# A change to a kernel

A Trainium2 kernel in raw Bass. Each change is traced through the code before it is run; then its result is given, and at the end why.

## The inputs

From the reference program:

~~~python
D_MODEL = 1024
BATCH = 1
SEQ = 256
DEPTH = 1
MIX_WIDTH = D_MODEL
SGU_GROUPS = 4
SGU_CH = D_MODEL // 8
SGU_WIDTH = SGU_GROUPS * SGU_CH
CHUNK = 128
DIFF_HEADS = 4
DIFF_QK_DIM = D_MODEL // 16
DIFF_V_DIM = 2 * DIFF_QK_DIM
DIFF_QK_WIDTH = DIFF_HEADS * 2 * DIFF_QK_DIM
DIFF_WIDTH = DIFF_HEADS * DIFF_V_DIM
Q_BLOCK = 128
IN_WIDTH = 2 * SGU_WIDTH + 2 * DIFF_QK_WIDTH + DIFF_WIDTH
MEM_LEN = 256
MEM_HEADS = 4
MEM_HEAD_DIM = D_MODEL // MEM_HEADS
MEM_WIDTH = MEM_HEADS * MEM_HEAD_DIM
N_GROUPS = 4
EXPERTS_PER_GROUP = 8
N_EXPERTS = N_GROUPS * EXPERTS_PER_GROUP
TOP_K = 2
D_EXPERT = D_MODEL // 2
EXPERT_BLOCK = 128
RMS_EPS = 1e-6
LN_EPS = 1e-5
N_MIXERS = 2
ATT_HEADS = 8
ATT_HEAD_DIM = D_MODEL // ATT_HEADS
MOBA_BLOCK = 256
MOBA_TOPK = 3
MOBA_QUERY_CHUNK = 32
MLSTM_HEADS = 8
MLSTM_DV = D_MODEL // MLSTM_HEADS
MLSTM_DQK = MLSTM_DV // 2
MLSTM_CHUNK = 64
GATE_SOFTCAP = 15.0
D_FF = 4 * D_MODEL
N_ATTN_LAYERS = (DEPTH + N_MIXERS - 1) // N_MIXERS
def setup_inputs(seed=0):
    out = dict(first_inputs(seed))
    for name, value in second_inputs(seed + 1).items():
        if name != "x":
            out[name + "_2"] = value
    return out
def setup_inputs(seed=0):
    import zlib
    import numpy as np
    out = dict(_drawn_inputs(seed))
    spreads = {}
    factors = {'sgu_ln_b': 3.914,
     'lambda_k1': 4.558,
     'lambda_q2': 4.616,
     'norm_xq': 2.844,
     'norm_mem': 3.618,
     'b_router_group': 50.016,
     'b_router_expert': 30.916,
     'norm_ffn': 3.055}
    for name, (base, spread) in spreads.items():
        noise = np.random.default_rng([zlib.crc32(name.encode()), seed]).standard_normal(out[name].shape)
        drawn = base * np.exp(spread * noise) if base else spread * noise
        out[name] = __import__('jax').numpy.asarray(drawn.astype(out[name].dtype))
    for name, factor in factors.items():
        out[name] = (out[name] * factor).astype(out[name].dtype)
    return out
~~~

## The kernel

This version passes the check below. Parts that the changes do not touch are left out, as marked.

~~~python
import math
import concourse.bass as bass
from concourse import mybir
# ... lines 4 to 9 stand in the diff
P = 128
PIECE = 4096
UNIT = PIECE // 2
RING = 9
SLOTS = 64
TILE = 8192
NEG = -1.0e30
RMS_EPS = 1e-6
LN_EPS = 1e-5
class Count:
    def __init__(self, nc, name, order):
        self.sem = nc.alloc_semaphore(name)
        self.value = {}
        self.made = 0
        for key in order:
            self.value[key] = len(self.value) + 1
    def at(self, key):
        return self.sem, self.value[key]
    def inc(self, key):
        self.made += 1
        assert self.value[key] == self.made, key
        return self.sem, 1
# ... lines 32 to 35 left out
    def inc(self):
        self.made += 1
        return self.sem, 1
    def last(self):
        return self.sem, self.made
class Banks:
    def __init__(self, nc, plan, prefix):
        turn, kept, self.bank = list(range(8)), {}, {}
# ... lines 44 to 59 left out
    def freed(self, name):
        return self.free[self.bank[name]].at(name)
    def inc(self, name):
        return self.free[self.bank[name]].sem, 1
    def before(self, name):
        sem, value = self.freed(name)
        return (sem, value - 1) if value > 1 else None
class Loads:
    def __init__(self, nc):
        self.nc, self.sems = nc, {}
    def inc(self, name):
        if name not in self.sems:
            self.sems[name] = self.nc.alloc_semaphore("load_" + name)
        return self.sems[name], 16
    def after(self, name, n):
        return self.inc(name)[0], 16 * n
# ... lines 76 to 82 stand in the diff
            nc.gpsimd.sem_inc(self.sems[name], self.AHEAD)
    def at(self, name, experts):
        return self.sems[name], experts + self.AHEAD
    def inc(self, name):
        return self.sems[name], 1
# ... lines 88 to 95 left out
s6a s6b t4 km2
# ... lines 97 to 106 stand in the diff
pT00@4 pT01@5 pT10@6 pT11@7 +v0.0 +v0.1 -v0.0 -v0.1 q0 k0 q1 s0 s1 k1 q2 t0 t1 s2 s3 k2 a0 a1
# ... lines 108 to 112 left out
def build_program(nc, a, out):
    _, S, D = a["x"].shape
    NH = S // P
    KC = D // P
    M = a["mem"].shape[1]
    GROUPS, CHUNK = a["sgu_b"].shape[1:]
# ... lines 119 to 122 left out
    NG = a["b_router_group"].shape[1]
    NE = a["b_router_expert"].shape[1]
# ... lines 125 to 132 left out
    JT = P // SLOTS
    NR = NG + NE
    ROOT_D = float(D) ** -0.5
    assert ROOT_D == 2.0 ** -5
    PE, DVE, SC, POOL, SP = nc.tensor, nc.vector, nc.scalar, nc.gpsimd, nc.sync
    at = -(-nc.sbuf_base // 32) * 32
    ring = nc.alloc_sbuf_tensor("ring", [P, RING * PIECE], F32)
    arena = [nc.alloc_sbuf_tensor(f"arena{i}", [P, 2048], F32) for i in range(7)]
    arena_at = at + RING * PIECE * 4
    def rounded(name, n, offset):
        return nc.alloc_sbuf_tensor_at(name, [P, n], F32R, offset=offset)
# ... lines 144 to 146 left out
    ident = nc.alloc_sbuf_tensor("ident", [P, P], F32)
    ones = nc.alloc_sbuf_tensor("ones", [P, P], F32)
    alibi = nc.alloc_sbuf_tensor("alibi", [P, S], F32)
    iota = nc.alloc_sbuf_tensor("iota", [P, P], F32)
    gains = nc.alloc_sbuf_tensor("gains", [P, 6, KC], F32)
    small = nc.alloc_sbuf_tensor("small", [P, 128], F32)
    pos = nc.alloc_sbuf_tensor("pos", [P, NH, NE + 1], F32)
    wts = nc.alloc_sbuf_tensor("wts", [P, NH, NE + 1], F32)
    spill_flag = nc.alloc_sbuf_tensor("spill_flag", [1, 1], I32)
    banks = [nc.alloc_psum_tensor(f"bank{i}", [P, 512], F32) for i in range(8)]
# ... lines 157 to 160 left out
    X, XN, XT = tok(arena[0]), tok(arena[1]), chunks(arena[2])
    LOW0, LOW1 = slot_at(5), slot_at(5) + TILE
    def pieces(*slots):
        return [ring[:, o:o + UNIT] for s_ in slots for o in (s_ * PIECE, s_ * PIECE + UNIT)]
    def weight_parts(name, offset):
# ... lines 166 to 171 stand in the diff
        return w.rearrange("(c p) n -> p c n", p=P)[:, :, 256 * i:256 * (i + 1)]
# ... lines 173 to 199 left out
    for i in range(NF):
# ... lines 201 to 214 stand in the diff
    lane2_sem = [nc.alloc_semaphore(f"second_lane{i}") for i in range(len(lanes2))]
    slot_sem = [nc.alloc_semaphore(f"expert_slot{i}") for i in range(RING)]
    high1 = Count(nc, "first_high", order1)
    split1 = Count(nc, "first_split", order1)
    unit1 = Count(nc, "first_multiplied", order1)
    early1 = Count(nc, "first_tokens0", [u for u in order1 if u[:2] in ("v.", "va", "ou", "vm", "om")])
# ... lines 221 to 224 left out
    bank1 = Banks(nc, FIRST_BANKS, "first_")
    consts = Count(nc, "constants", ("zero", "ones", "half", "ident", "dist", "alibi", "iota", "tri1", "tri", "rank"))
    squares = Count(nc, "squares", ("h0", "h1", "mem0", "mem1", "xq0", "xq1", "ffn0", "ffn1", "z0", "z1", "pre0", "pre1"))
# ... lines 228 to 234 stand in the diff
                   + [f"{t}{h}{c}" for t in ("xqT", "fT", "pT", "eT") for h in range(2) for c in range(2)])
    t_high = Count(nc, "turned_high", [f"{t}{h}{c}" for t in ("hT", "memT", "xqT", "pT", "eT") for h in range(2)
# ... lines 237 to 252 left out
    o_scaled = Count(nc, "o_scaled", (0, 1))
# ... lines 254 to 263 stand in the diff
    GAIN_NAMES = ("norm_mix", "norm_xq", "norm_mem", "norm_ffn", "norm_mix_pre_2", "norm_ffn_pre_2")
    vv = arena[5][:, 0:1024].rearrange("p (h n) -> p h n", h=NH)
    sgu_raw = arena[6][:, 0:512].rearrange("p (g s) -> p g s", g=GROUPS)
# ... lines 267 to 275 left out
    memT = [chunks(rounded("memT_high", 2048, arena_at + 2 * TILE)), chunks(rounded("memT_low", 2048, LOW0))]
    mixedT = [chunks(rounded("mixed_high", 2048, arena_at + 6 * TILE)), chunks(rounded("mixed_low", 2048, LOW1))]
    xqT = [chunks(rounded("xqT_high", 2048, arena_at + 4 * TILE)), chunks(rounded("xqT_low", 2048, LOW1))]
    omT = [chunks(rounded("omT_high", 2048, arena_at + 2 * TILE)), chunks(rounded("omT_low", 2048, LOW0))]
# ... lines 280 to 286 left out
    memX, kmT = tok(arena[3]), chunks(arena[3])
# ... lines 288 to 303 left out
    def stat(tag, h):
        return small[:, {"h": 16, "mem": 88, "xq": 16, "ffn": 16, "pre": 20}[tag] + (1 if tag == "pre" else 2) * h:][:, 0:1]
    def flat(t):
        return t.rearrange("p c t -> p (c t)")
    R = arena[3]
    def tile3(at_, n):
        return R[:, at_:at_ + NH * n].rearrange("p (h n) -> p h n", h=NH)
    wr = R[:, 0:KC * NR].rearrange("p (c n) -> p c n", c=KC)
    rb = R[:, 320:320 + NR]
    tri = R[:, 384:512]
    rank = R[:, 512:544]
    logits = tile3(560, NR)
    lg = logits[:, :, 0:NG]
    top, gate_g = tile3(640, 1), tile3(642, 1)
    eg, hot_g = tile3(656, NG), tile3(664, NG)
    el = tile3(688, EPG)
    tmp = tile3(704, NE)
# ... lines 321 to 327 stand in the diff
        return banks[plan.bank[name]]
    def three(o, lhs, rhs, start, stop):
        (lh, ll), (rh, rl) = lhs, rhs
        PE.matmul(o, lh, rh, start=start, stop=False, skip_group_check=True)
        PE.matmul(o, lh, rl, start=False, stop=False, skip_group_check=True)
        return PE.matmul(o, ll, rh, start=False, stop=stop, skip_group_check=True)
    def features(u, plan, split, unit, parts, buffer, x, ready=()):
        PE.wait_ge(*split.at(u))
        w = [t[:, :].rearrange("p (c n) -> p c n", c=KC) for t in parts[buffer[0][u]]]
        bank = open_bank(plan, u)
# ... lines 338 to 344 left out
    def rows(u, plan, split, unit, early, parts, buffer, x, into, first_row, n_rows, closing, ready=None,
             halves=(0, 1)):
        PE.wait_ge(*split.at(u))
        w = [t[:, :].rearrange("p (c n) -> p c n", c=n_rows) for t in parts[buffer[0][u]]]
        for h in halves:
            if ready:
                PE.wait_ge(*ready[h])
            for j, name in enumerate(into[h]):
                for c in range(n_rows):
                    f = first_row + c
# ... lines 355 to 364 stand in the diff
                bank = open_bank(plan, f"{tag}{h}{c4}")
                for c in range(4):
                    last = PE.transpose(bank[:, c * P:(c + 1) * P], s[:, h, 4 * c4 + c, :], ident[:, :])
                last.then_inc(*turned.inc(f"{count_tag or tag}{h}{c4}"))
    def round_high(u, order, lanes, lane_sem, parts, buffer, high, unit):
# ... lines 370 to 374 left out
    def evacuate(plan, name, dst, scale=1.0, func=None):
        SC.activation(dst, banks[plan.bank[name]][:, :], func or ACT.Copy, scale=scale).then_inc(*plan.inc(name))
    def turned_highs(plan, tag, h, dst, gain, count_tag=None):
        for c4 in range(2):
            name = f"{count_tag or tag}{h}{c4}"
            SC.wait_ge(*turned.at(name))
            for c in range(4):
                k = 4 * c4 + c
                last = SC.activation(dst[:, k, h * P:(h + 1) * P],
                                     banks[plan.bank[f"{tag}{h}{c4}"]][:, c * P:(c + 1) * P], ACT.Copy,
                                     scale=gains[:, gain, k:k + 1])
            last.then_inc(*t_high.inc(name))
    def square_sum(src, dump, name, s):
        SC.activation(dump, src, ACT.Square, scale=ROOT_D, accum_out=s).then_inc(*squares.inc(name))
    def scale_half(tag, h, dst, src):
        SC.wait_ge(*rstd.at(f"{tag}{h}"))
        SC.activation(dst[:, h, 512:1024], src[:, h, 512:1024], ACT.Copy, scale=stat(tag, h)).then_inc(*rows_s.inc(f"{tag}{h}"))
# ... lines 392 to 396 left out
    def turned_lows(plan, tag, h, dst, gain, count_tag=None):
        high, low = dst
# ... lines 399 to 407 left out
    def mean_and_scale(tag, h, dst, src):
        name, r = f"{tag}{h}", stat(tag, h)
        DVE.wait_ge(*squares.at(name))
        DVE.tensor_scalar(r, r, RMS_EPS, None, ALU.add).then_inc(*meansq.inc(name))
        DVE.wait_ge(*rstd.at(name))
        DVE.tensor_scalar(dst[:, h, 0:512], src[:, h, 0:512], r, None, ALU.mult).then_inc(*rows_v.inc(name))
# ... lines 414 to 459 left out
    def first_gpsimd():
        POOL.memset(ident[:, :], 0.0).then_inc(*consts.inc("zero"))
        POOL.memset(ones[:, :], 1.0).then_inc(*consts.inc("ones"))
        POOL.memset(minus_half, -0.5).then_inc(*consts.inc("half"))
        POOL.wait_ge(*consts.at("zero"))
        POOL.affine_select(out=ident[:, :], in_=ident[:, :], compare_op=ALU.not_equal, fill=1.0, base=0,
                           pattern=[[-1, P]], channel_multiplier=1).then_inc(*consts.inc("ident"))
        POOL.iota(alibi[:, :], pattern=[[1, S]], base=-P, channel_multiplier=-1,
                  allow_small_or_imprecise_dtypes=True).then_inc(*consts.inc("dist"))
# ... lines 469 to 475 stand in the diff
        rsqrt("sgu", var)
        for n in range(NH):
            POOL.wait_ge(*vnorm.at(n))
            if n == 0:
                POOL.wait_ge(*loads.after("sgu", 4))
            POOL.tensor_tensor(v[:, n, :], v[:, n, :], bc[:, 0:512], ALU.mult).then_inc(*vgain.inc(f"m{n}"))
            POOL.wait_ge(*vgain.at(f"m{n}"))
            POOL.tensor_tensor(v[:, n, :], v[:, n, :], bc[:, 512:1024], ALU.add).then_inc(*vgain.inc(n))
        POOL.wait_ge(*bank1.freed("sguw"))
        POOL.affine_select(out=sgu_wT, in_=sgu_wT, compare_op=ALU.is_ge, fill=0.0, base=0,
                           pattern=[[0, GROUPS], [1, P]], channel_multiplier=-1).then_inc(*masked.inc("sguw"))
# ... lines 487 to 493 left out
        POOL.memset(tri, 1.0).then_inc(*consts.inc("tri1"))
        POOL.wait_ge(*consts.at("tri1"))
        POOL.affine_select(out=tri, in_=tri, compare_op=ALU.is_gt, fill=0.0, base=0, pattern=[[1, P]],
                           channel_multiplier=-1).then_inc(*consts.inc("tri"))
        POOL.iota(rank, pattern=[[-1, NE]], base=NE, channel_multiplier=0,
                  allow_small_or_imprecise_dtypes=True).then_inc(*consts.inc("rank"))
        rsqrt("ffn0", stat("ffn", 0))
        rsqrt("ffn1", stat("ffn", 1))
# ... lines 502 to 516 stand in the diff
        def diff_scores(u):
# ... lines 518 to 556 left out
        def o_turn(qb):
# ... lines 558 to 561 left out
            last.then_inc(*turned.inc(f"oT{qb}"))
        def mem_scores(h):
            PE.wait_ge(*bank1.freed(f"qm{h}"))
            bank = open_bank(bank1, f"ms{h}")
            for qb in range(NH):
                for c in range(2):
# ... lines 568 to 573 stand in the diff
            for kb in range(M // P):
                for qb in range(NH):
                    o = kb * S + qb * P
                    last = PE.transpose(bank[:, o:o + P], scratch(h)[:, qb * M + kb * P:qb * M + (kb + 1) * P],
                                        ident[:, :])
            last.then_inc(*probs_turned.inc(f"m{h}"))
        def mem_apply(h):
            pT = scratch(h).rearrange("p (k q) -> p k q", q=S)
            PE.wait_ge(*bank1.freed(f"mt{h}"))
            if h % 2 == 0:
                PE.wait_ge(*bank1.freed(f"vm{h // 2}.0"))
                PE.wait_ge(*bank1.freed(f"vm{h // 2}.1"))
            bank = open_bank(bank1, f"mo{h}")
            for c in range(2):
                for kb in range(M // P):
                    o = h * MHD + c * P
                    last = PE.matmul(bank[:, c * S:(c + 1) * S], vm[:, kb, o:o + P], pT[:, kb, :],
                                     start=kb == 0, stop=kb == M // P - 1)
            last.then_inc(*applied.inc(f"m{h}"))
# ... lines 593 to 602 left out
        bank = open_bank(bank1, "sguw")
# ... lines 604 to 616 left out
        diff_scores(3)
# ... lines 618 to 624 stand in the diff
            diff_apply(u - 3)
            if u == 4:
                for h in range(NH):
                    PE.wait_ge(*bank1.freed(f"memT{h}0"))
                    PE.wait_ge(*bank1.freed(f"memT{h}1"))
# ... lines 630 to 640 left out
        for unit in (2, 3):
# ... lines 642 to 648 left out
        PE.wait_ge(*bank1.freed("xqT00"))
        PE.wait_ge(*bank1.freed("xqT01"))
        f("qm0", xqT, ("xqT10", "xqT11"))
        f("qm1", xqT)
# ... lines 653 to 700 stand in the diff
            round_high(u, order1, lanes1, lane1_sem, parts1, buffer1, high1, unit1)
        def feature_out(u, dst, scale=1.0, func=None):
            SC.wait_ge(*unit1.at(u))
            evacuate(bank1, u, dst, scale, func)
# ... lines 705 to 732 left out
        def mem_turn_out(h):
            SC.wait_ge(*probs_turned.at(f"m{h}"))
            evacuate(bank1, f"mt{h}", scratch(h))
        def mem_out(h):
            SC.wait_ge(*applied.at(f"m{h}"))
            if h == 0:
                SC.wait_ge(*unit1.at("vm1.1"))
            SC.activation(flat(omT[0][:, 2 * h:2 * h + 2, :]), banks[bank1.bank[f"mo{h}"]][:, :],
                          ACT.Copy).then_inc(*head_high.inc(f"m{h}"))
# ... lines 742 to 811 left out
        for qb in range(NH):
            SC.wait_ge(*turned.at(f"oT{qb}"))
            SC.activation(mixedT[0][:, 4:8, qb * P:(qb + 1) * P],
                          banks[bank1.bank[f"oT{qb}"]][:, :].rearrange("p (h t) -> p h t", t=P), ACT.Copy,
                          scale=small[:, 1:2]).then_inc(*o_high.inc(qb))
# ... lines 817 to 826 left out
        SC.wait_ge(*turned.at("oT1"))
        SC.wait_ge(*early1.at("vm0.1"))
        evacuate(bank1, "vm0.0", vm[:, 0, 0:512])
        SC.wait_ge(*unit1.at("vm0.1"))
        evacuate(bank1, "vm0.1", vm[:, 1, 0:512])
        high("qm0")
        turned_highs(bank1, "xqT", 0, xqT[0], G_XQ)
        turned_highs(bank1, "xqT", 1, xqT[0], G_XQ)
# ... lines 835 to 884 stand in the diff
        SC.activation(e2, e2, ACT.Exp).then_inc(*chosen_exp.inc("expert"))
    def first_vector():
        def low(u):
            take_low(u, order1, lanes1, parts1, buffer1, high1, split1)
# ... lines 889 to 930 left out
        def mem_soft_a(h):
            s_ps = banks[bank1.bank[f"ms{h}"]][:, :].rearrange("p (q k) -> p q k", q=NH)
            st = stats(h)
            DVE.wait_ge(*scored.at(f"m{h}"))
            DVE.tensor_reduce(st[:, 0:2], s_ps, AX, ALU.max).then_inc(*own_v.inc())
            DVE.wait_ge(*own_v.last())
            DVE.tensor_scalar(st[:, 2:4], st[:, 0:2], -MSCALE, None, ALU.mult).then_inc(*negmax.inc(f"m{h}"))
        def mem_soft_b(h):
            sc = scratch(h).rearrange("p (q k) -> p q k", q=NH)
            st = stats(h)
            DVE.wait_ge(*bank1.freed(f"ms{h}"))
            DVE.reciprocal(st[:, 6:8], st[:, 4:6]).then_inc(*own_v.inc())
            DVE.wait_ge(*own_v.last())
            DVE.tensor_tensor(sc, sc, st[:, 6:8].unsqueeze(2).to_broadcast([P, NH, M]),
                              ALU.mult).then_inc(*softened.inc(f"m{h}"))
        def mem_low(h):
            DVE.wait_ge(*head_high.at(f"m{h}"))
# ... lines 948 to 960 stand in the diff
        turned_lows(bank1, "hT", 0, hT, G_MIX)
# ... lines 962 to 1033 left out
        for qb in range(NH):
            DVE.wait_ge(*o_high.at(qb))
            o = slice(qb * P, (qb + 1) * P)
            DVE.scalar_tensor_tensor(
                out=mixedT[1][:, 4:8, o], in0=banks[bank1.bank[f"oT{qb}"]][:, :].rearrange("p (h t) -> p h t", t=P),
                scalar=small[:, 1:2], in1=mixedT[0][:, 4:8, o].bitcast(F32), op0=ALU.mult,
                op1=ALU.subtract).then_inc(*bank1.inc(f"oT{qb}"))
# ... lines 1041 to 1047 stand in the diff
        low("qm0")
        turned_lows(bank1, "xqT", 0, xqT, G_XQ)
# ... lines 1050 to 1082 stand in the diff
            return ap.to_broadcast([P, NH, n])
        def first_max_a(hot, top_, src, n):
            DVE.wait_ge(*own_v.last())
            DVE.tensor_reduce(top_, src, AX, ALU.max).then_inc(*own_v.inc())
        def first_max_b(hot, top_, src, n):
            DVE.tensor_tensor(hot, src, wide(top_, n), ALU.is_equal).then_inc(*own_v.inc())
        def first_max_c(hot, n):
            DVE.tensor_tensor(hot, hot, rank[:, 0:n].unsqueeze(1).to_broadcast([P, NH, n]), ALU.mult).then_inc(*own_v.inc())
# ... lines 1091 to 1093 left out
        def first_max_d(hot, n):
            DVE.tensor_tensor(hot, hot, wide(best, n), ALU.is_equal).then_inc(*own_v.inc())
            DVE.wait_ge(*own_v.last())
        def over_groups(dst, sel, h):
            return DVE.tensor_tensor(dst.rearrange("p (g e) -> p g e", g=NG),
                                     sel[:, h, :].unsqueeze(1).to_broadcast([P, NG, EPG]),
# ... lines 1100 to 1109 stand in the diff
        first_max_b(hot_g, top, lg, NG)
# ... lines 1111 to 1114 left out
        DVE.tensor_reduce(gate_g, eg, AX, ALU.add).then_inc(*own_v.inc())
# ... lines 1116 to 1130 left out
        DVE.scalar_tensor_tensor(out=el2, in0=hot1, scalar=-3.0e38, in1=el, op0=ALU.mult, op1=ALU.add).then_inc(*own_v.inc())
# ... lines 1132 to 1144 left out
        over_groups(assigned[:, 1, :], asel, 1).then_inc(*chosen.inc("assigned"))
# ... lines 1146 to 1153 left out
        DVE.tensor_tensor(wsel, wsel, el2, ALU.add).then_inc(*own_v.inc())
        DVE.wait_ge(*own_v.last())
        over_groups(wts[:, 0, 0:NE], wsel, 0).then_inc(*own_v.inc())
        over_groups(wts[:, 1, 0:NE], wsel, 1).then_inc(*own_v.inc())
# ... lines 1158 to 1172 stand in the diff
    first_scalar()
# ... lines 1174 to 1179 left out
    XTE = arena[4][:, 512:1024]
    SILU = arena[4][:, 1024:1024 + DE // JT]
# ... lines 1182 to 1188 stand in the diff
    SP_IOTA = arena[6][:, 1024:1024 + P]
    hn = XN.rearrange("t h (c p) -> t h c p", p=P)
# ... lines 1191 to 1194 left out
    def gather(q, n, j):
# ... lines 1196 to 1202 left out
        last.then_inc(*q.inc("gathered"))
    def turn_rows(q, n, j, hidden_read):
# ... lines 1205 to 1210 stand in the diff
            last = PE.transpose(MISC[:, h * P:(h + 1) * P], ROUTE[:, j, h, :], ident[:, :])
        last.then_inc(*q.inc("turned"))
    def gate_up(q, n, w):
        PE.wait_ge(*q.at("xT", n + 1))
        PE.wait_ge(*q.at("hidden", n))
# ... lines 1216 to 1260 left out
    def hiddenT_out(q, n):
        SC.wait_ge(*q.at("hidden_turned", n + 1))
        SC.wait_ge(*q.at("down", n))
        SC.activation(HT[:, 0:HCH * P], MISC[:, 256:256 + HCH * P], ACT.Copy).then_inc(*q.inc("hiddenT"))
    def y_high_out(q, n, j):
# ... lines 1266 to 1268 left out
        SC.activation(YS[0][:, :], DN[:, 0:NY], ACT.Copy, scale=SLOT_WEIGHT[:, j:j + 1]).then_inc(*q.inc("y_high"))
# ... lines 1270 to 1280 stand in the diff
            g = gain_ffn[:, c::CPT].unsqueeze(2).to_broadcast([P, JT, SLOTS])
            last = DVE.tensor_tensor(XTE[:, c * P:(c + 1) * P].rearrange("p (t s) -> p t s", t=JT),
                                     GATH[:, c * P:(c + 1) * P].rearrange("p (t s) -> p t s", t=JT), g, ALU.mult)
        last.then_inc(*q.inc("xT"))
    def routeT_out(q, n, j, scattered):
        DVE.wait_ge(*q.at("turned", n + 1))
# ... lines 1287 to 1293 left out
        DVE.tensor_tensor(HID, GU[:, DE // JT:NGU], SILU, ALU.mult).then_inc(*q.inc("hidden"))
    def y_low_out(q, n, j):
        DVE.wait_ge(*q.at("y_high", n + 1))
        DVE.scalar_tensor_tensor(out=YS[1][:, :], in0=DN[:, 0:NY], scalar=SLOT_WEIGHT[:, j:j + 1],
                                 in1=YS[0][:, :].bitcast(F32), op0=ALU.mult, op1=ALU.subtract).then_inc(*q.inc("y"))
# ... lines 1299 to 1301 left out
        for i, src in enumerate((w_gate, w_up)):
# ... lines 1303 to 1332 left out
    def vector_step(n, n0, more=True):
# ... lines 1334 to 1337 left out
        if more:
            routeT_out(q, n + 1, (j + 1) % 3, n - 1)
# ... lines 1340 to 1354 stand in the diff
    tensor_begin()
# ... lines 1356 to 1371 left out
    tensor_step(NE - 1, NE - 1, 0, more=False)
    scalar_step(NE - 1, NE - 1, more=False)
# ... lines 1374 to 1380 stand in the diff
    sq = Handoffs(nc, "spill_")
# ... lines 1382 to 1411 left out
        for engine in engines:
# ... lines 1413 to 1424 left out
        for engine in engines:
# ... lines 1426 to 1478 left out
    def second_tensor():
        def f(u, x, ready=()):
            features(u, bank2, split2, unit2, parts2, buffer2, x, ready)
        def r(u, x, into, first_row, n_rows, closing, ready=None, halves=(0, 1)):
            rows(u, bank2, split2, unit2, early2, parts2, buffer2, x, into, first_row, n_rows, closing, ready, halves)
        def out_rows(tag, x, unit, of, halves=(0, 1)):
            into = [[f"{tag}.{h}.{j}" for j in range(2)] for h in range(NH)]
            if unit == 0:
                for h in halves:
                    for j in range(2):
                        open_bank(bank2, f"{tag}.{h}.{j}")
            r(f"{tag}{unit}", x, into, 2 * unit, 2, unit == of - 1, halves=halves)
# ... lines 1491 to 1580 left out
    def second_scalar():
        def high(u):
            round_high(u, order2, lanes2, lane2_sem, parts2, buffer2, high2, unit2)
        def part_squares(tag, h, names):
            s = small[:, 16 + 2 * h:18 + 2 * h]
            for j in range(2):
                SC.activation(tok(arena[2])[:, h, 512 * j:512 * (j + 1)], banks[bank2.bank[names[j]]][:, :], ACT.Square,
                              scale=ROOT_D, accum_out=s[:, j:j + 1]).then_inc(*part_sq.inc(f"{tag}{h}{j}"))
        QSCALE = float(DH2) ** -0.5
        def feature_out(u, dst, scale=1.0):
# ... lines 1591 to 1700 left out
        def low(u):
            take_low(u, order2, lanes2, parts2, buffer2, high2, split2)
# ... lines 1703 to 1877 left out
~~~

## The check

Each version is built for the chip and then run in the instruction-level simulator with its race detector on. The run must end, and the outputs must be finite and agree with the reference within bounds. A version can fail by a data race, a semaphore race, a deadlock, NaN or inf, wrong values, a read of memory that it has not written, or a refusal by the build. The simulator fills memory that was never written with NaN and refuses most reads of bytes that still belong to an earlier tile.

## Change 1, to the kernel above

~~~diff
--- before.py
+++ after.py
@@ -4,6 +4,7 @@
 F32 = mybir.dt.float32
 I32 = mybir.dt.int32
 F32R = mybir.dt.float32r
+BF16 = mybir.dt.bfloat16
 ALU = mybir.AluOpType
 ACT = mybir.ActivationFunctionType
 AX = mybir.AxisListType.X
@@ -76,7 +77,7 @@
 class Handoffs:
     AHEAD = 3
     def __init__(self, nc, prefix):
-        names = ("built", "gathered", "rows", "turned", "xT", "routeT", "gate_up", "silu", "hidden",
+        names = ("built", "route", "gathered", "rows", "turned", "xT", "routeT", "gate_up", "silu", "hidden",
                  "hidden_turned", "hiddenT", "down", "slot_weight", "y_high", "y", "scattered")
         self.sems = {name: nc.alloc_semaphore(prefix + name) for name in names}
         for name in names:
@@ -97,10 +98,10 @@
 s7a s7b t5 km3
 t6 +out.0.0@0 +out.0.1@1 +out.1.0@2 +out.1.1@3 t7
 -O0 -O1 oT0 oT1 -out.0.0 -out.0.1 -out.1.0 -out.1.1
-+vm0.0 +vm0.1 -vm0.0 -vm0.1 xqT00 xqT01 xqT10 xqT11 +vm1.0 +vm1.1 qm0 qm1
-ms0 qm2 ms1 qm3 ms2 mt0 -vm1.0 -vm1.1 ms3 mt1 mo0 mt2 mo1
-+om.0.0@0 +om.0.1@1 +om.1.0@2 +om.1.1@3 mt3 mo2 mo3 -om.0.0 -om.0.1 -om.1.0 -om.1.1
-fT00@4 fT01@5 fT10@6 fT11@7 logits@4 +acc0@0 +acc1@1 +acc2@2 +acc3@3 ranks@5
++vm0.0 +vm0.1 -vm0.0 -vm0.1 xqT00 xqT01 xqT10 xqT11 +vm1.0@4 +vm1.1@5 qm0 qm1
+ms0 qm2 mt0 ms1 qm3 mo0 mt1 ms2 mo1@7 ms3@6 +om.0.0@0 +om.0.1@1 +om.1.0@2 +om.1.1@3 -vm1.0 -vm1.1
+mt2@4 mt3@5 mo2@6 mo3@7 fT00@4 fT01@5 logT0@6 fT10@4 fT11@5 logits@6 logT1@7
+-om.0.0 -om.0.1 -om.1.0 -om.1.1 +acc0@0 +acc1@1 +acc2@2 +acc3@3 ranks@5
 """
 SECOND_BANKS = """
 +z0@0 +z1@1 +z2@2 +z3@3 -z0 -z1 -z2 -z3
@@ -166,6 +167,7 @@
         return [[rounded(f"{name}_{part}{i}", UNIT, offset + (2 * i + k) * TILE)
                  for k, part in enumerate(("high", "low"))] for i in range(2)]
     lanes1, parts1 = pieces(0, 1, 2, 6, 7, 8), weight_parts("w1", slot_at(3))
+    parts1.append([rounded("w1_high2", UNIT, arena_at + 4 * TILE), rounded("w1_low2", UNIT, LOW1)])
     lanes2, parts2 = pieces(3, 4, 5, 6), weight_parts("w2", slot_at(0))
     parts2.append([rounded(f"w2_{part}2", UNIT, slot_at(7) + k * TILE) for k, part in enumerate(("high", "low"))])
     def columns(w, i):
@@ -201,14 +203,14 @@
         second[f"y{i}"] = row_pair(w_down2, i)
     order1, order2 = list(first), list(second)
     w_gate, w_up = a["w_gate"], a["w_up"]
-    def buffers(order, alone=()):
+    def buffers(order, alone):
         of, before, held, turn = {}, {}, {}, 0
         for u in order:
             b = 2 if u in alone else turn % 2
             turn += u not in alone
-            of[u], before[u], held[b] = b, held.get(b), u
+            of[u], before[u], held[b] = b, alone.get(u, held.get(b)), u
         return of, before
-    buffer1, buffer2 = buffers(order1), buffers(order2, ("o3",))
+    buffer1, buffer2 = buffers(order1, {"om3": "qm3"}), buffers(order2, {"o3": None})
     w_down = a["w_down"][0].rearrange("e (c p) n -> e p c n", p=P)
     loads = Loads(nc)
     lane1_sem = [nc.alloc_semaphore(f"first_lane{i}") for i in range(len(lanes1))]
@@ -228,7 +230,7 @@
     meansq = Count(nc, "mean_square", ("h0", "h1", "sgu", "mem0", "mem1", "o0", "o1", "xq0", "xq1", "ffn0", "ffn1", "z0",
                                        "p0", "z1", "p1", "a0", "a1", "pre0", "pre1", "y0", "y1"))
     rstd = Count(nc, "rstd", list(meansq.value))
-    rows_v = Count(nc, "scaled_rows_v", ("h0", "h1", "mem0", "mem1", "xq0", "xq1", "ffn0", "ffn1", "p0", "p1", "pre0", "pre1"))
+    rows_v = Count(nc, "scaled_rows_v", ("h0", "h1", "mem0", "mem1", "xq0", "xq1", "p0", "p1", "pre0", "pre1"))
     rows_s = Count(nc, "scaled_rows_s", ("h0", "h1", "mem0", "mem1", "xq0", "xq1", "ffn0", "ffn1", "x0", "x1", "pre0", "pre1"))
     turned = Count(nc, "turned", [f"{t}{h}{c}" for t in ("hT",) for h in range(2) for c in range(2)] + ["sguw"]
                    + [f"memT{h}{c}" for h in range(2) for c in range(2)] + ["oT0", "oT1"]
@@ -254,10 +256,11 @@
     o_high = Count(nc, "o_high", (0, 1))
     lam_done = Count(nc, "lambda", ("sums", "minus", "neg", "subln"))
     lam_exp = Count(nc, "lambda_exp", ("exp",))
-    logits_mm = Count(nc, "logits_multiplied", ("logits", "ranks", "acc"))
+    logits_mm = Count(nc, "logits_multiplied", ("turned0", "logits0", "turned1", "logits1", "ranks"))
+    rank_parts = Count(nc, "rank_parts", ("ones", "tri"))
     chosen = Count(nc, "chosen", ("top", "m12", "den", "assigned"))
     chosen_exp = Count(nc, "chosen_exp", ("group", "expert"))
-    routed = Count(nc, "routed", ("routed",))
+    spill_known = Count(nc, "spill_known", ("flag",))
     own_v = Chain(nc, "vector_steps")
     own_s = Chain(nc, "scalar_steps")
     G_MIX, G_XQ, G_MEM, G_FFN, G_PRE2, G_FFN2 = range(6)
@@ -321,7 +324,11 @@
     m1, m2, e2, den, best = [tile3(768 + 2 * i, 1) for i in range(5)]
     hot1, hot2, el2 = tile3(784, EPG), tile3(800, EPG), tile3(816, EPG)
     wsel, asel = tile3(832, EPG), tile3(848, EPG)
-    assigned = tile3(864, NE)
+    logT = R[0:NR, 928:928 + NH * P].rearrange("p (h t) -> p h t", h=NH)
+    def half_words(name, at_, n):
+        return nc.alloc_sbuf_tensor_at(name, [P, n], BF16, offset=arena_at + 3 * TILE + 4 * at_)[:, :]
+    tri16, ones16 = half_words("tri16", 1184, P), half_words("ones16", 1248, P)
+    assigned = half_words("assigned", 1312, NH * NE).rearrange("p (h n) -> p h n", h=NH)
     def open_bank(plan, name):
         if before := plan.before(name):
             PE.wait_ge(*before)
@@ -355,10 +362,9 @@
                     last = three(banks[plan.bank[name]][:, :], [t[:, f, h * P:(h + 1) * P] for t in x],
                                  [t[:, c, 512 * j:512 * (j + 1)] for t in w], f == 0, closing and c == n_rows - 1)
             last.then_inc(*(early.inc(u) if h == 0 else unit.inc(u)))
-    def turn(plan, tag, ready, count_tag=None):
-        src = {"memT": memX}.get(tag, XN)
+    def turn(plan, tag, ready, count_tag=None, src=XN, halves=(0, 1)):
         s = src.rearrange("t h (c p) -> t h c p", p=P)
-        for h in range(NH):
+        for h in halves:
             for r in ready[h]:
                 PE.wait_ge(*r)
             for c4 in range(2):
@@ -469,7 +475,7 @@
         POOL.wait_ge(*consts.at("dist"))
         POOL.affine_select(out=alibi[:, :], in_=alibi[:, :], compare_op=ALU.is_ge, fill=NEG, base=P,
                            pattern=[[-1, S]], channel_multiplier=1).then_inc(*consts.inc("alibi"))
-        POOL.iota(iota[:, :].rearrange("p (j s) -> p j s", j=JT), pattern=[[0, JT], [1, SLOTS]], base=0,
+        POOL.iota(iota[:, :].rearrange("p (j s) -> p j s", j=JT), pattern=[[0, JT], [1, SLOTS]], base=1,
                   channel_multiplier=0, allow_small_or_imprecise_dtypes=True).then_inc(*consts.inc("iota"))
         rsqrt("h0", stat("h", 0))
         rsqrt("h1", stat("h", 1))
@@ -502,15 +508,15 @@
     def first_tensor():
         def f(u, x, ready=()):
             features(u, bank1, split1, unit1, parts1, buffer1, x, ready)
-        def r(u, x, into, first_row, n_rows, closing, ready=None):
-            rows(u, bank1, split1, unit1, early1, parts1, buffer1, x, into, first_row, n_rows, closing, ready)
-        def out_rows(tag, x, unit, ready=None):
+        def r(u, x, into, first_row, n_rows, closing, ready=None, halves=(0, 1)):
+            rows(u, bank1, split1, unit1, early1, parts1, buffer1, x, into, first_row, n_rows, closing, ready, halves)
+        def out_rows(tag, x, unit, ready=None, halves=(0, 1)):
             into = [[f"{tag}.{h}.{j}" for j in range(2)] for h in range(NH)]
             if unit == 0:
                 for h in range(NH):
                     for j in range(2):
                         open_bank(bank1, f"{tag}.{h}.{j}")
-            r(f"{tag}{unit}", x, into, 2 * unit, 2, unit == 3, ready)
+            r(f"{tag}{unit}", x, into, 2 * unit, 2, unit == 3, ready, halves)
         def open_pair(tag):
             for h in range(NH):
                 open_bank(bank1, f"{tag}.{h}")
@@ -568,6 +574,18 @@
                     last = PE.matmul(bank[:, qb * M:(qb + 1) * M], qmT[:, 2 * h + c, qb * P:(qb + 1) * P],
                                      kmT[:, 2 * h + c, :], start=c == 0, stop=c == 1)
             last.then_inc(*scored.inc(f"m{h}"))
+        def logits_turned(h):
+            PE.wait_ge(*bank1.freed(f"fT{h}0"))
+            PE.wait_ge(*bank1.freed(f"fT{h}1"))
+            bank = open_bank(bank1, f"logT{h}")
+            for k in range(KC):
+                last = PE.matmul(bank[0:NR, 0:P], wr[:, k, :], XT[:, k, h * P:(h + 1) * P], start=k == 0,
+                                 stop=k == KC - 1)
+            last.then_inc(*logits_mm.inc(f"turned{h}"))
+        def logits_of(h):
+            bank = open_bank(bank1, "logits") if h == 0 else banks[bank1.bank["logits"]]
+            PE.wait_ge(*bank1.freed(f"logT{h}"))
+            PE.transpose(bank[:, 64 * h:64 * h + NR], logT[:, h, :], ident[0:NR, 0:NR]).then_inc(*logits_mm.inc(f"logits{h}"))
         def mem_turn(h):
             PE.wait_ge(*softened.at(f"m{h}"))
             bank = open_bank(bank1, f"mt{h}")
@@ -618,7 +636,7 @@
         diff_turn(1)
         diff_apply(0)
         f("k1", hT)
-        turn(bank1, "memT", [(rows_v.at(f"mem{h}"), rows_s.at(f"mem{h}")) for h in range(NH)])
+        turn(bank1, "memT", [(rows_v.at(f"mem{h}"), rows_s.at(f"mem{h}")) for h in range(NH)], src=memX)
         for u in range(4, 8):
             diff_scores(u)
             diff_turn(u - 2)
@@ -653,48 +671,50 @@
         PE.wait_ge(*bank1.freed("km3"))
         mem_scores(0)
         f("qm2", xqT)
+        mem_turn(0)
         mem_scores(1)
         f("qm3", xqT)
+        mem_apply(0)
+        mem_turn(1)
         mem_scores(2)
-        mem_turn(0)
         r("vm1.1", memT, [["vm1.0"], ["vm1.1"]], 4, 4, True)
+        mem_apply(1)
         mem_scores(3)
-        mem_turn(1)
-        mem_apply(0)
+        PE.wait_ge(*bank1.freed("mo0"))
+        out_rows("om", omT, 0)
         mem_turn(2)
-        mem_apply(1)
+        mem_turn(3)
         PE.wait_ge(*bank1.freed("mo1"))
-        out_rows("om", omT, 0)
-        mem_turn(3)
+        out_rows("om", omT, 1)
         mem_apply(2)
         mem_apply(3)
-        out_rows("om", omT, 1)
+        PE.wait_ge(*bank1.freed("mo2"))
+        out_rows("om", omT, 2, halves=(0,))
         PE.wait_ge(*bank1.freed("mo3"))
-        out_rows("om", omT, 2)
-        out_rows("om", omT, 3)
-        turn(bank1, "fT", [(rows_v.at(f"ffn{h}"), rows_s.at(f"ffn{h}")) for h in range(NH)])
+        out_rows("om", omT, 3, halves=(0,))
+        out_rows("om", omT, 2, halves=(1,))
+        x2 = [(bank1.freed(f"om.{h}.0"), bank1.freed(f"om.{h}.1")) for h in range(NH)]
+        turn(bank1, "fT", x2, src=X, halves=(0,))
+        out_rows("om", omT, 3, halves=(1,))
         PE.wait_ge(*loads.after("router", 3))
-        bank = open_bank(bank1, "logits")
-        for h in range(NH):
-            PE.wait_ge(*bank1.freed(f"fT{h}0"))
-            PE.wait_ge(*bank1.freed(f"fT{h}1"))
-            for k in range(KC):
-                last = PE.matmul(bank[:, h * 64:h * 64 + NR], XT[:, k, h * P:(h + 1) * P], wr[:, k, :],
-                                 start=k == 0, stop=k == KC - 1)
-        last.then_inc(*logits_mm.inc("logits"))
+        logits_turned(0)
+        turn(bank1, "fT", x2, src=X, halves=(1,))
+        logits_of(0)
+        logits_turned(1)
+        logits_of(1)
         for h in range(NH):
             for j in range(2):
                 acc = open_bank(bank1, f"acc{2 * h + j}")
                 last = PE.matmul(acc[:, :], ident[:, :], X[:, h, 512 * j:512 * (j + 1)], start=True, stop=True,
                                  skip_group_check=True)
         PE.wait_ge(*chosen.at("assigned"))
-        PE.wait_ge(*consts.at("tri"))
+        PE.wait_ge(*rank_parts.at("tri"))
         bank = open_bank(bank1, "ranks")
-        PE.matmul(bank[:, 0:NE], tri, assigned[:, 0, :], start=True, stop=True)
-        PE.matmul(bank[:, NE:2 * NE], tri, assigned[:, 1, :], start=True, stop=False)
-        PE.matmul(bank[:, NE:2 * NE], ones[:, :], assigned[:, 0, :], start=False, stop=True)
-        PE.matmul(bank[:, 2 * NE:3 * NE], ones[:, :], assigned[:, 0, :], start=True, stop=False)
-        PE.matmul(bank[:, 2 * NE:3 * NE], ones[:, :], assigned[:, 1, :], start=False,
+        PE.matmul(bank[:, 0:NE], tri16, assigned[:, 0, :], start=True, stop=True)
+        PE.matmul(bank[:, NE:2 * NE], tri16, assigned[:, 1, :], start=True, stop=False)
+        PE.matmul(bank[:, NE:2 * NE], ones16, assigned[:, 0, :], start=False, stop=True)
+        PE.matmul(bank[:, 2 * NE:3 * NE], ones16, assigned[:, 0, :], start=True, stop=False)
+        PE.matmul(bank[:, 2 * NE:3 * NE], ones16, assigned[:, 1, :], start=False,
                   stop=True).then_inc(*logits_mm.inc("ranks"))
     def first_scalar():
         def high(u):
@@ -835,50 +855,60 @@
         high("qm1")
         feature_out("qm0", flat(qmT[:, 0:2, :]))
         high("qm2")
+        high("qm3")
         feature_out("qm1", flat(qmT[:, 2:4, :]))
-        high("qm3")
         SC.wait_ge(*turned.at("xqT11"))
         mem_exp(0)
+        high("vm1.1")
+        mem_turn_out(0)
         feature_out("qm2", flat(qmT[:, 4:6, :]))
         mem_exp(1)
-        high("vm1.1")
+        high("om0")
+        mem_turn_out(1)
+        mem_out(0)
         feature_out("qm3", flat(qmT[:, 6:8, :]))
-        mem_turn_out(0)
         mem_exp(2)
-        high("om0")
+        high("om1")
         SC.wait_ge(*early1.at("vm1.1"))
         evacuate(bank1, "vm1.0", vm[:, 0, 512:1024])
         SC.wait_ge(*unit1.at("vm1.1"))
         evacuate(bank1, "vm1.1", vm[:, 1, 512:1024])
-        mem_turn_out(1)
-        mem_out(0)
+        mem_out(1)
         mem_exp(3)
-        high("om1")
+        high("om2")
         mem_turn_out(2)
-        mem_out(1)
         mem_turn_out(3)
+        high("om3")
         mem_out(2)
-        high("om2")
         mem_out(3)
-        high("om3")
         SC.dma_start(wr, a["w_router"].rearrange("p (c n) -> p c n", c=KC)).then_inc(*loads.inc("router"))
         SC.dma_start(rb[:, 0:NG], a["b_router_group"].partition_broadcast(P)
                      .rearrange("q l n -> q (l n)")).then_inc(*loads.inc("router"))
         SC.dma_start(rb[:, NG:NR], a["b_router_expert"].partition_broadcast(P)
                      .rearrange("q l n -> q (l n)")).then_inc(*loads.inc("router"))
-        for h in range(NH):
-            SC.wait_ge(*bank1.freed(f"om.{h}.0"))
-            SC.wait_ge(*bank1.freed(f"om.{h}.1"))
-            square_sum(X[:, h, :], XN[:, h, :], f"ffn{h}", stat("ffn", h))
-        for h in range(NH):
-            scale_half("ffn", h, XN, X)
-        for h in range(NH):
+        def token_chunks(h):
             SC.wait_ge(*turned.at(f"fT{h}1"))
             for c in range(4):
                 k = 4 + c
                 last = SC.activation(XT[:, k, h * P:(h + 1) * P], banks[bank1.bank[f"fT{h}1"]][:, c * P:(c + 1) * P],
                                      ACT.Copy, scale=gains[:, G_FFN, k:k + 1])
             last.then_inc(*bank1.inc(f"fT{h}1"))
+        def token_squares(h):
+            SC.wait_ge(*bank1.freed(f"om.{h}.0"))
+            SC.wait_ge(*bank1.freed(f"om.{h}.1"))
+            square_sum(X[:, h, :], XN[:, h, :], f"ffn{h}", stat("ffn", h))
+        def token_rows(h):
+            SC.wait_ge(*rstd.at(f"ffn{h}"))
+            SC.activation(XN[:, h, :], X[:, h, :], ACT.Copy, scale=stat("ffn", h)).then_inc(*rows_s.inc(f"ffn{h}"))
+        token_squares(0)
+        token_chunks(0)
+        token_squares(1)
+        token_rows(0)
+        token_chunks(1)
+        token_rows(1)
+        SC.wait_ge(*consts.at("tri"))
+        SC.activation(ones16, ones[:, :], ACT.Copy).then_inc(*rank_parts.inc("ones"))
+        SC.activation(tri16, tri, ACT.Copy).then_inc(*rank_parts.inc("tri"))
         SC.wait_ge(*chosen.at("top"))
         SC.activation(eg, eg, ACT.Exp).then_inc(*chosen_exp.inc("group"))
         SC.wait_ge(*chosen.at("m12"))
@@ -948,13 +978,25 @@
             c = slice(2 * h, 2 * h + 2)
             DVE.tensor_tensor(flat(omT[1][:, c, :]), banks[bank1.bank[f"mo{h}"]][:, :],
                               flat(omT[0][:, c, :]).bitcast(F32), ALU.subtract).then_inc(*bank1.inc(f"mo{h}"))
-        def add_to_x(tag):
-            for h in range(NH):
-                DVE.wait_ge(*(early1 if h == 0 else unit1).at(f"{tag}3"))
-                for j in range(2):
-                    xs = X[:, h, 512 * j:512 * (j + 1)]
-                    name = f"{tag}.{h}.{j}"
-                    DVE.tensor_tensor(xs, banks[bank1.bank[name]][:, :], xs, ALU.add).then_inc(*bank1.inc(name))
+        def add_to_x(tag, h):
+            DVE.wait_ge(*(early1 if h == 0 else unit1).at(f"{tag}3"))
+            for j in range(2):
+                xs = X[:, h, 512 * j:512 * (j + 1)]
+                name = f"{tag}.{h}.{j}"
+                DVE.tensor_tensor(xs, banks[bank1.bank[name]][:, :], xs, ALU.add).then_inc(*bank1.inc(name))
+        def token_chunks(h):
+            DVE.wait_ge(*turned.at(f"fT{h}0"))
+            DVE.tensor_tensor(XT[:, 0:4, h * P:(h + 1) * P],
+                              banks[bank1.bank[f"fT{h}0"]][:, :].rearrange("p (c t) -> p c t", c=4),
+                              gains[:, G_FFN, 0:4].unsqueeze(2).to_broadcast([P, 4, P]),
+                              ALU.mult).then_inc(*bank1.inc(f"fT{h}0"))
+        def token_mean(h):
+            DVE.wait_ge(*squares.at(f"ffn{h}"))
+            DVE.tensor_scalar(stat("ffn", h), stat("ffn", h), RMS_EPS, None, ALU.add).then_inc(*meansq.inc(f"ffn{h}"))
+        def logits_copy(h):
+            DVE.wait_ge(*logits_mm.at(f"turned{h}"))
+            DVE.tensor_scalar(logT[:, h, :], banks[bank1.bank[f"logT{h}"]][0:NR, 0:P], 1.0, None,
+                              ALU.mult).then_inc(*bank1.inc(f"logT{h}"))
         for h in range(NH):
             DVE.wait_ge(*loads.after(f"x{h}", 1))
             mean_and_scale("h", h, XN, X)
@@ -1041,7 +1083,8 @@
         low("out3")
         low("vm0.0")
         low("vm0.1")
-        add_to_x("out")
+        add_to_x("out", 0)
+        add_to_x("out", 1)
         for h in range(NH):
             mean_and_scale("xq", h, XN, X)
         low("vm1.0")
@@ -1050,33 +1093,32 @@
         turned_lows(bank1, "xqT", 1, xqT, G_XQ)
         low("qm1")
         low("qm2")
+        mem_soft_a(0)
         low("qm3")
-        mem_soft_a(0)
         mem_soft_b(0)
         mem_soft_a(1)
+        low("vm1.1")
         mem_soft_b(1)
-        low("vm1.1")
         mem_soft_a(2)
-        mem_soft_b(2)
         low("om0")
         mem_low(0)
+        mem_soft_b(2)
         mem_soft_a(3)
-        mem_soft_b(3)
         low("om1")
         mem_low(1)
+        mem_soft_b(3)
+        low("om2")
+        low("om3")
         mem_low(2)
-        low("om2")
         mem_low(3)
-        low("om3")
-        add_to_x("om")
-        for h in range(NH):
-            mean_and_scale("ffn", h, XN, X)
-        for h in range(NH):
-            DVE.wait_ge(*turned.at(f"fT{h}0"))
-            DVE.tensor_tensor(XT[:, 0:4, h * P:(h + 1) * P],
-                              banks[bank1.bank[f"fT{h}0"]][:, :].rearrange("p (c t) -> p c t", c=4),
-                              gains[:, G_FFN, 0:4].unsqueeze(2).to_broadcast([P, 4, P]),
-                              ALU.mult).then_inc(*bank1.inc(f"fT{h}0"))
+        add_to_x("om", 0)
+        token_chunks(0)
+        token_mean(0)
+        add_to_x("om", 1)
+        token_mean(1)
+        logits_copy(0)
+        token_chunks(1)
+        logits_copy(1)
         choose_experts()
     def choose_experts():
         def wide(ap, n):
@@ -1100,10 +1142,14 @@
                                      hot_g[:, h, :].unsqueeze(2).to_broadcast([P, NG, EPG]), ALU.mult)
         DVE.memset(pos[:, :, NE:NE + 1], -1.0).then_inc(*own_v.inc())
         DVE.memset(wts[:, :, NE:NE + 1], 0.0).then_inc(*own_v.inc())
-        DVE.wait_ge(*logits_mm.at("logits"))
+        DVE.wait_ge(*logits_mm.at("logits1"))
         DVE.wait_ge(*consts.at("rank"))
-        DVE.tensor_tensor(logits, banks[bank1.bank["logits"]][:, 0:128].rearrange("p (h n) -> p h n", h=NH)[:, :, 0:NR],
-                          rb.unsqueeze(1).to_broadcast([P, NH, NR]), ALU.add).then_inc(*bank1.inc("logits"))
+        DVE.wait_ge(*loads.after("router", 3))
+        for h in range(NH):
+            DVE.wait_ge(*rstd.at(f"ffn{h}"))
+            last = DVE.scalar_tensor_tensor(out=logits[:, h, :], in0=banks[bank1.bank["logits"]][:, 64 * h:64 * h + NR],
+                                            scalar=stat("ffn", h), in1=rb, op0=ALU.mult, op1=ALU.add)
+        last.then_inc(*bank1.inc("logits"))
         DVE.wait_ge(*bank1.freed("logits"))
         first_max_a(hot_g, top, lg, NG)
         DVE.wait_ge(*own_v.last())
@@ -1158,15 +1204,14 @@
         DVE.wait_ge(*logits_mm.at("ranks"))
         place = pos[:, :, 0:NE]
         ranks = banks[bank1.bank["ranks"]]
-        DVE.tensor_scalar(place, ranks[:, 0:2 * NE].rearrange("p (h n) -> p h n", h=NH), 1.0, None, ALU.add).then_inc(*own_v.inc())
+        DVE.scalar_tensor_tensor(out=place, in0=ranks[:, 0:2 * NE].rearrange("p (h n) -> p h n", h=NH), scalar=1.0,
+                                 in1=assigned, op0=ALU.add, op1=ALU.mult).then_inc(*own_v.inc())
         DVE.wait_ge(*own_v.last())
-        DVE.tensor_tensor(place, place, assigned, ALU.mult).then_inc(*own_v.inc())
-        DVE.wait_ge(*own_v.last())
-        DVE.tensor_scalar(place, place, -1.0, None, ALU.add).then_inc(*own_v.inc())
+    def find_spill():
+        ranks = banks[bank1.bank["ranks"]]
         DVE.tensor_reduce(den[:, 0, :], ranks[:, 2 * NE:3 * NE], AX, ALU.max).then_inc(*bank1.inc("ranks"))
         DVE.wait_ge(*bank1.freed("ranks"))
-        DVE.tensor_scalar(spill_flag[:, :], den[0:1, 0, :], float(SLOTS), None, ALU.is_gt).then_inc(*routed.inc("routed"))
-        DVE.wait_ge(*routed.at("routed"))
+        DVE.tensor_scalar(spill_flag[:, :], den[0:1, 0, :], float(SLOTS), None, ALU.is_gt).then_inc(*spill_known.inc("flag"))
     first_sync()
     first_gpsimd()
     first_tensor()
@@ -1182,7 +1227,7 @@
     HID = arena[4][:, 1280:1280 + DE // JT]
     HT = arena[4][:, 1536:2048]
     YS = [rounded("y_high", 512, arena_at + 5 * TILE), rounded("y_low", 512, arena_at + 3 * TILE)]
-    SLOT_WEIGHT = arena[3][:, 1024:1027]
+    SLOT_WEIGHT = arena[3][:, 1344:1347]
     ONEHOT = arena[5][:, 512:512 + 3 * NH * SLOTS].rearrange("p (j h s) -> p j h s", j=3, h=NH)
     ROUTE = arena[5][:, 1024:1024 + 3 * NH * P].rearrange("p (j h s) -> p j h s", j=3, h=NH)
     ROUTET = rounded("routeT", 3 * NH * P, arena_at + 6 * TILE)[:, :].rearrange("p (j h t) -> p j h t", j=3, h=NH)
@@ -1205,6 +1250,7 @@
         PE.wait_ge(*q.at("rows", n + 1))
         for c in range(CPT):
             PE.transpose(GATH[:, c * P:(c + 1) * P], ROWS[:, c * P:(c + 1) * P], ident[:, :])
+        PE.wait_ge(*q.at("route", n + 1))
         PE.wait_ge(*q.at("routeT", n))
         PE.wait_ge(*q.at("hiddenT", hidden_read))
         for h in range(NH):
@@ -1270,11 +1316,12 @@
     def build(q, e, j, places, turned_):
         DVE.wait_ge(*q.at("turned", turned_))
         for h in range(NH):
-            DVE.tensor_scalar(ONEHOT[:, j, h, :], places[:, 0:SLOTS], pos[:, h, bass.ds(e, 1)], None, ALU.is_equal)
+            last = DVE.tensor_scalar(ONEHOT[:, j, h, :], places[:, 0:SLOTS], pos[:, h, bass.ds(e, 1)], None, ALU.is_equal)
+        last.then_inc(*q.inc("built"))
         for h in range(NH):
             last = DVE.tensor_scalar(ROUTE[:, j, h, :], places[:, :], pos[:, h, bass.ds(e, 1)], wts[:, h, bass.ds(e, 1)],
                                      ALU.is_equal, ALU.mult)
-        last.then_inc(*q.inc("built"))
+        last.then_inc(*q.inc("route"))
     def xT_out(q, n):
         DVE.wait_ge(*q.at("turned", n + 1))
         for c in range(CPT):
@@ -1340,15 +1387,16 @@
             xT_out(q, n + 1)
         y_low_out(q, n, j)
     def tensor_begin():
-        PE.wait_ge(*routed.at("routed"))
+        for h in range(NH):
+            PE.wait_ge(*rows_s.at(f"ffn{h}"))
         gather(q, 0, 0)
         turn_rows(q, 0, 0, 0)
     def scalar_begin():
-        SC.wait_ge(*routed.at("routed"))
         rows_out(q, 0)
     def vector_begin():
         DVE.wait_ge(*consts.at("iota"))
         build(q, 0, 0, iota, 0)
+        find_spill()
         build(q, 1, 1, iota, 0)
         xT_out(q, 0)
         routeT_out(q, 0, 0, 0)
@@ -1374,7 +1422,7 @@
     vector_step(NE - 1, NE - 1, more=False)
     engines = (PE, DVE, SC, POOL, SP)
     for engine in engines:
-        engine.wait_ge(*routed.at("routed"))
+        engine.wait_ge(*spill_known.at("flag"))
     spill = nc.values_load(spill_flag[0:1, 0:1], min_val=0, max_val=1)
     scatter(q, NE - 1, (NE - 1) % 3, 0, False)
     scatter(q, NE - 1, (NE - 1) % 3, 1, True)
~~~

### Trace

1. Hunks in order.
 - BF16 name; `Handoffs` gains "route"; FIRST_BANKS re-planned from `+vm1.0@4` to `ranks@5`.
 - A third `parts1` buffer at arena4 and LOW1; `buffers` takes a dict, `om3` waiting on `qm3`.
 - `rows_v` loses ffn0/1; `logits_mm` renamed keys; `rank_parts`, `spill_known` new, `routed` gone.
 - R words: `logT` 928, `tri16` 1184, `ones16` 1248, `assigned` 1312 (bf16); `SLOT_WEIGHT` to 1344.
 - `turn` gets src and halves; iota base 1.
 - Tensor, scalar and vector orders of the memory heads, `om`, `fT` and logits changed; `place` fused; `find_spill` deferred; `build` split; begin waits changed.

2. Third weight buffer. `rounded("w1_high2", UNIT, arena_at + 4 * TILE)` has the bytes of `xqT_high`; `w1_low2` at LOW1 those of `xqT_low`. Does `om3` overwrite xqT while `qm3` reads it? `before["om3"]` is `alone.get` = "qm3", the last feature unit over xqT. `round_high` is handed `unit1` and `buffer1`, but its wait line is left out. SC also executes `feature_out("qm3")`, which waits `unit1.at("qm3")`, before `high("om3")`, so the printed order closes it. The low write follows the high through `high1`. The others still alternate: qm2, vm1.1, om1 in one buffer and qm3, om0, om2 in the other. Slot 5 was already needed until om3 through `omT_low` at LOW0; its later load is in left-out lines.

3. Bank plan against PE order. PE opens ms0, qm2, mt0, ms1, qm3, mo0, mt1, ms2, mo1, ms3, om.*, mt2, mt3, mo2, mo3, fT00, fT01, logT0, fT10, fT11, logits, logT1, acc, ranks. The plan has the same order. Bank 6 ends ms3, mo2, logT0, logits; bank 7 mo1, mo3, logT1; bank 4 vm1.0, mt2, fT00, fT10; bank 5 vm1.1, mt3, fT01, fT11, ranks. Each successor waits on the previous `freed`, so the per-bank counts stay in order.

4. Deadlock over the heads. SC `high("qm3")` precedes `feature_out("qm1")`: it needs unit qm1, which does not need that evacuation. DVE `mem_soft_b(0)` needs SC's exp 0; that needs negmax m0, given before `low("qm3")`. `mem_out(0)` waits `unit1.at("vm1.1")`; PE reaches vm1.1 after `mem_scores(2)`, which needs qm2 freed, and SC issued that earlier. `mem_turn(1)` needs `mem_soft_b(1)`, after `low("vm1.1")`, whose high is before SC's `mem_turn_out(0)`. `high("om2")` needs unit om0: that needs mo0 freed by `mem_low(0)`, after `low("om0")`, all earlier. At the end, `mem_turn_out(3)` needs softened m3: `mem_soft_b(3)` after exp 3, which SC issues earlier. `high("om3")` then lets `low("om3")` pass before `mem_low(2)`. No cycle.

5. Token halves. XT and omT_high are both arena2. Does `token_chunks(0)` overwrite omT while `out_rows("om", omT, 3, halves=(1,))` reads it? Half 0 writes `XT[:, k, 0:128]`; om3 half 1 reads `t[:, f, 128:256]` for f = 6, 7. The columns are disjoint. Half 0's reads precede the fT transposes, and the Trainium skill's TensorE page states that matmuls complete in program order. `fT1` waits on `om.1.*` freed, after om3's half 1. The early and unit counts go om2, om3 in order for either half.

6. Logits. `bank[0:NR, 0:P]` takes wr (128x36) by XT (128x128): 36 partitions, 128 columns. DVE copies 36 rows to `logT`; `logits_of` transposes 36x128 into 128x36 columns at 0 and 64. `logits` at bank 6 waits on logT0 freed. `logits_copy(0)` stands after `token_mean(1)`, which needs SC's `token_squares(1)`, after SC's `token_chunks(0)`; nothing there needs PE past fT0 and om3. The row scale commutes with the projection: `logits * rstd + rb`, with waits on `rstd` and on `loads.after("router", 3)`. Only one PSUM tensor enters that DVE instruction.

7. XN. `token_squares` dumps into XN[:, h], then `token_rows` overwrites it after `rstd`, hence after the squares. PE's fT now reads X, which is final. `tensor_begin` waits both `rows_s`, which now cover full rows.

8. Arena3 bytes. logT 928..1184, tri16 64 words to 1248, ones16 to 1312, assigned 32 words to 1344, SLOT_WEIGHT 1344..1347: no overlap. kmT's last read is `mem_scores(3)`, before the applied counts. SC writes `ones16` and `tri16` after `consts.at("tri")`, and PE waits for the second count. Both matmul operands are bf16; 0 and 1 are exact and sums are fp32 in PSUM. No reduction writes bf16.

9. Places. `(rank + 1) * assigned` is 0 or 1-based; iota runs 1..64, so 0 and the -1 pad never match. `SP_IOTA`'s construction is left out; a copy of iota shifted by SLOTS would keep the meaning.

10. Route split. `built` follows the two ONEHOT writes and `route` the ROUTE writes; `turn_rows` waits `q.at("route", n + 1)` before transposing ROUTE. Initial counts are raised for every name in the loop, the spill copy included. `slot_weight` code is partly left out.

11. Removed wait. Before, PE waited on `routed`, which came after the last read of bank 5. Now `build(q, 0, ...)` raises built and route, then `find_spill` reads `ranks[:, 2 * NE:3 * NE]` from bank 5. Can PE write bank 5 meanwhile? Before `xT_out(q, 0)`, PE may reach GATH writes and MISC writes; GU needs xT and so comes after `find_spill`, and DN follows GU. So bank 5 must hold GU or DN. The assignment of GATH, MISC, GU and DN to banks is left out. The Trainium skill's PSUM page makes same-bank access by two engines a collision, so this one stays open without a printed violation.

12. Spill flag. Every engine waits `spill_known.at("flag")`, which follows the flag's write; the reduction's result is waited for through `freed("ranks")`.

13. Weighing: no certain fault on the printed lines. The riskiest new access is `find_spill`'s read of bank 5, partly closed by DVE order before `xT_out` and hence before GU and DN; GATH and MISC hang on unseen bank numbers. The XT/omT sharing is closed by column halves. The forecast is a pass, with a data race on bank 5 as the main alternative.

Verdict before the run: it passes the check (chance of passing: 70 in 100).

### Result

The version passed the check.

## Why change 1 passed

A near version failed with a data race:

~~~text
PsumBankConflict: PSUM bank conflict (core 0): DVE READ(bank5) and the earlier PE WRITE(bank5) both use PSUM bank 5, partitions 0-31, and nothing orders them: the earlier instruction is PE instruction #1263 and engine DVE is only synchronized with PE instructions through #1261.
Prior Instruction I-1680 :  PE Matmult out=[dt.float32@bank5_set+64:[[512, 128], [1, 32]]] in=[dt.bfloat16@assigned_73_set+32:[[64, 128], [1, 32]], dt.bfloat16@ones16_72_set:[[128, 128], [1, 128]]] start_tensor_calc=False stop_tensor_calc=True tile_size=(128, 128) tile_position=(0, 0)  update:S[logits_multiplied]++1
[cut]
~~~

From that version to this one:

~~~diff
--- before.py
+++ after.py
@@ -257,5 +257,5 @@
     lam_done = Count(nc, "lambda", ("sums", "minus", "neg", "subln"))
     lam_exp = Count(nc, "lambda_exp", ("exp",))
-    logits_mm = Count(nc, "logits_multiplied", ("turned0", "logits0", "turned1", "logits1", "ranks", "counts"))
+    logits_mm = Count(nc, "logits_multiplied", ("turned0", "logits0", "turned1", "logits1", "ranks"))
     rank_parts = Count(nc, "rank_parts", ("ones", "tri"))
     chosen = Count(nc, "chosen", ("top", "m12", "den", "assigned"))
@@ -713,9 +713,8 @@
         PE.matmul(bank[:, 0:NE], tri16, assigned[:, 0, :], start=True, stop=True)
         PE.matmul(bank[:, NE:2 * NE], tri16, assigned[:, 1, :], start=True, stop=False)
-        PE.matmul(bank[:, NE:2 * NE], ones16, assigned[:, 0, :], start=False,
-                  stop=True).then_inc(*logits_mm.inc("ranks"))
+        PE.matmul(bank[:, NE:2 * NE], ones16, assigned[:, 0, :], start=False, stop=True)
         PE.matmul(bank[:, 2 * NE:3 * NE], ones16, assigned[:, 0, :], start=True, stop=False)
         PE.matmul(bank[:, 2 * NE:3 * NE], ones16, assigned[:, 1, :], start=False,
-                  stop=True).then_inc(*logits_mm.inc("counts"))
+                  stop=True).then_inc(*logits_mm.inc("ranks"))
     def first_scalar():
         def high(u):
@@ -1211,5 +1210,4 @@
     def find_spill():
         ranks = banks[bank1.bank["ranks"]]
-        DVE.wait_ge(*logits_mm.at("counts"))
         DVE.tensor_reduce(den[:, 0, :], ranks[:, 2 * NE:3 * NE], AX, ALU.max).then_inc(*bank1.inc("ranks"))
         DVE.wait_ge(*bank1.freed("ranks"))
~~~

The easiest place to break is bank 5. Five matmuls fill it: `[:, 0:NE]`, `[:, NE:2 * NE]` twice, then `[:, 2 * NE:3 * NE]` twice. DVE waits on `logits_mm.at("ranks")` and then computes `place` from columns 0 to 63. In the passing version `.then_inc(*logits_mm.inc("ranks"))` sits on the fifth matmul. The skill says matmuls complete in program order, so that one count covers all five, including the columns that `find_spill` reads later.

The near version put "ranks" on the third matmul and a new key "counts" on the fifth, with the "counts" wait only in `find_spill`. The message names the fifth matmul: output at bank 5 +64, 32 columns, inputs `assigned` +32 and `ones16`. It is PE #1263, while DVE was synchronized only through #1261, two matmuls earlier, which matches the third. The DVE instruction is not named; it is likely the `place` read, since `find_spill` waited for "counts".

The columns are disjoint (0 to 63 against 64 to 95), which does not help. The message's rule is by bank and partitions, and the PSUM skill page says that a different address in the same bank and quadrant still collides. On a chip that could raise `PSUM_COLLISION` if the two accesses overlap in time, with wrong data likely for the reader; not run.

The trace in hindsight. The outcome was right, but the decisive point was missed. Step 11 looked at bank 5 only for `find_spill` against PE's later writes. No step checked which of the five matmuls carries "ranks" before the `place` read; step 13 therefore ranked another access as the riskiest.

Step 8 is false in "before the applied counts": `mem_scores(3)` follows `mem_apply(0)` and `mem_apply(1)`, so it precedes only those of m2 and m3. The overlap finding survives for the router loads, because `mem_out(3)` waits for m3 before them; any wait before GpSimd's writes of `tri` and `rank` into the same arena is in left-out lines.

The pass settles step 11's doubt for the simulator. Steps 2, 9, 10 and 11 leaned partly on left-out lines: the `round_high` wait, `SP_IOTA`, the slot weights and the bank numbers.

To carry over. When several matmuls fill one PSUM bank and quadrant and another engine reads part of it, check that the count the reader waits on covers the last matmul into that bank and quadrant that PE issues without waiting for the read, even when the reader's columns were finished earlier.
